# A change to a kernel

A Trainium2 kernel in raw Bass for eight cores. Each change is traced through the code before it is run; then its result is given, and at the end why.

## The inputs

From the reference program:

~~~python
D_MODEL = 1024
BATCH = 16
SEQ = 2048
DEPTH = 2
A_GROUPS = 8
A_GROUP_DIM = D_MODEL // 16
A_DIM = A_GROUPS * A_GROUP_DIM
B_GROUPS = 8
B_GROUP_DIM = D_MODEL // 16
B_DIM = B_GROUPS * B_GROUP_DIM
MIX_DIM = A_DIM + B_DIM
IN_EVEN = 2 * A_DIM + 3 * B_DIM
A_CONV_WIDTH = 31
B_CONV_WIDTH = 3
CHUNK = 128
C_GROUPS = 8
C_GROUP_DIM = D_MODEL // 8
C_DIM = C_GROUPS * C_GROUP_DIM
D_FF = 4 * D_MODEL
N_EVEN = (DEPTH + 1) // 2
N_ODD = DEPTH // 2
RMS_EPS = 1e-6
LN_EPS = 1e-5
kernel_name = "hybrid_conformer_shortconv_gmlp_trunk"
def setup_inputs(seed: int = 0) -> dict:
    key = jax.random.key(seed)
    ks = iter(jax.random.split(key, 32))
    def nrm(shape, scale):
        return jax.random.normal(next(ks), shape, jnp.float32) * scale
    def gain(shape):
        return 1.0 + nrm(shape, 0.02)
    d = D_MODEL
    return {
        "x": nrm((BATCH, SEQ, d), 1.0),
        "ev_norm_g": gain((N_EVEN, d)),
        "ev_w_in": nrm((N_EVEN, d, IN_EVEN), d ** -0.5),
        "ev_conv_a_w": nrm((N_EVEN, A_CONV_WIDTH, A_DIM), A_CONV_WIDTH ** -0.5),
        "ev_conv_a_b": nrm((N_EVEN, A_DIM), 0.02),
        "ev_ln_a_g": gain((N_EVEN, A_DIM)),
        "ev_ln_a_b": nrm((N_EVEN, A_DIM), 0.02),
        "ev_conv_b_w": nrm((N_EVEN, B_CONV_WIDTH, B_DIM), B_CONV_WIDTH ** -0.5),
        "ev_w_out": nrm((N_EVEN, MIX_DIM, d), MIX_DIM ** -0.5),
        "od_norm_g": gain((N_ODD, d)),
        "od_w_in": nrm((N_ODD, d, 2 * C_DIM), d ** -0.5),
        "od_b_in": nrm((N_ODD, 2 * C_DIM), 0.02),
        "od_ln_v_g": gain((N_ODD, C_DIM)),
        "od_ln_v_b": nrm((N_ODD, C_DIM), 0.02),
        "od_w_s": nrm((N_ODD, C_GROUPS, CHUNK, CHUNK), CHUNK ** -0.5),
        "od_b_s": gain((N_ODD, C_GROUPS, CHUNK)),
        "od_w_out": nrm((N_ODD, C_DIM, d), C_DIM ** -0.5),
        "mlp_norm_g": gain((DEPTH, d)),
        "mlp_w1": nrm((DEPTH, d, D_FF), d ** -0.5),
        "mlp_w2": nrm((DEPTH, D_FF, d), D_FF ** -0.5),
        "final_norm_g": gain((d,)),
    }
~~~

## The kernel

This version passes the check below. Parts that the changes do not touch are left out, as marked.

~~~python
import contextlib
from collections import namedtuple
import numpy as np
import concourse.bass as bass
import concourse.mybir as mybir
from concourse.bass_utils import run_bass_kernel_spmd
F32 = mybir.dt.float32
BF16 = mybir.dt.bfloat16
AF = mybir.ActivationFunctionType
ALU = mybir.AluOpType
NCORES = 8
TOK = 4096
T = 1024
NTB = 8
NSLOT = 5
N_MT = 4
RMS_EPS = 1e-6
LN_EPS = 1e-5
SM_G = 0
SM_CB = 40
SM_BU = 52
SM_LNGV = 60
SM_LNBV = 68
SM_CAB = 76
SM_LNG = 92
SM_LNB = 108
SM_N = 124
class Signal:
    def __init__(self, sem, step, known):
        self.sem, self.step, self.known = sem, step, known
        self.n = 0
        self.at = {}
        self.seen = {}
    def done(self, key):
        self.n += self.step
        self.at[key] = self.n
        return self.step
# ... lines 38 to 41 left out
    def news(self, who, key):
        if self.seen.get(who, 0) >= self[key]:
            return False
        self.seen[who] = self[key]
        return True
Step = namedtuple("Step", "do key bank piece buf col", defaults=(None, None, None, None))
UNIQUE = ([("ev_in", c) for c in range(5)] + [("ev_out", d) for d in range(2)]
# ... lines 49 to 59 left out
    for mt in range(N_MT):
# ... lines 61 to 67 left out
class Order:
# ... lines 69 to 71 left out
        self.held = set()
# ... lines 73 to 75 left out
        self.n_sig = 0
        self.n_r = 0
        self.whole()
    def add(self, do, *key, **f):
        self.steps.append(Step(do, (do,) + key, **f))
    def bank(self):
        while True:
            b = self.turn % 8
            self.turn += 1
            if b not in self.held:
                return b
    def take(self, n):
        self.used += n
        return list(range(self.used - n, self.used))
    def load(self, slot, old):
        i = self.loaded
        if i < len(PIECES):
            self.loaded += 1
            self.slot[i] = slot
            self.add("w_in", i, piece=i, buf=slot, col=old)
    def release(self, i):
        self.load(self.slot[i], i)
    def sq(self, n, mt, hf, pr):
        self.add("sq", n, mt, hf, pr)
    def acc(self, n, mt, hf, pr):
        self.add("acc", n, mt, hf, pr)
    def sums(self, n, mt, hf):
        self.add("ss", n, mt, hf, bank=self.bank())
    def rows(self, n, mt, hf, cs=range(8)):
        for c in cs:
            self.add("xw", n, mt, hf, c)
# ... lines 107 to 109 left out
    def squares(self, n, mt, hf, pr):
        self.sq(n, mt, hf, pr)
        if n == 4 and (mt, hf) != (N_MT - 1, 1):
            for c in (2 * pr, 2 * pr + 1):
                self.add("yg", mt, hf, c)
# ... lines 115 to 173 left out
        self.add(do, mt, m, hf, bank=(bs, bv), piece=(ps, pv), buf=self.n_sig % 2)
        self.n_sig += 1
    def glu(self, mt, behind):
        ps, pv = self.take(2)
        self.add("x_halo", mt)
        n = 0
        for hf in range(2):
            for m in range(4):
                self.gated("glu", mt, m, hf, ps, pv)
# ... lines 183 to 194 stand in the diff
        for p in self.gates:
            self.release(p)
# ... lines 197 to 199 left out
    def b_gates(self, mt, m):
        self.add("c_halo", mt, m)
        for hf in range(2):
            self.gated("cv", mt, m, hf, self.pc, self.pbv)
        self.add("c_halo_out", mt, m)
# ... lines 205 to 207 left out
    def b_out(self, mt, m):
        for hf in range(2):
            self.add("bg", mt, m, hf, bank=self.bank(), piece=self.pbg)
    def b_branch(self, mt, m):
# ... lines 212 to 220 stand in the diff
        self.add("ln_var", mt, bank=b)
    def norm_silu(self, mt, m):
# ... lines 223 to 225 left out
    def out(self, mt, first):
# ... lines 227 to 233 left out
        for hf in range(2):
            for d in range(8):
# ... lines 236 to 241 left out
                for go in first.get(n, ()):
                    go()
# ... lines 244 to 277 stand in the diff
    def quadrants(self, mt, m):
        for g in range(4 * m, 4 * m + 4):
# ... lines 280 to 305 left out
    def mixer1(self, mt):
# ... lines 307 to 345 left out
        for hf in range(2):
            for d in range(8):
# ... lines 348 to 351 left out
                self.summed(3, mt, hf, d)
                if hf == 1 and d % 4 == 3:
# ... lines 354 to 379 stand in the diff
            self.out(mt, {1: [lambda: self.acc(4, mt - 1, 1, 3)], 6: [lambda: self.sums(4, mt - 1, 1), lambda: self.fin(mt - 1, 1)]} if mt else {})
            side = {}
            def at(k, fn, *a):
# ... lines 383 to 415 left out
def build_program(known=None):
# ... lines 417 to 419 left out
    dram = lambda n, s, k="ExternalInput", dt=F32: nc.dram_tensor(n, s, dt, kind=k).ap()
    x = dram("x", [N_MT, 2, 128, 8, 512])
    y = dram("y", [N_MT, 2, 128, 8, 512], "ExternalOutput")
    wts = dram("wts", [len(UNIQUE), 128, 4096])
# ... lines 424 to 429 stand in the diff
        h = sb("h", [128, 8, T])
        cols_f = sb("cols_f", [128, 4 * T])
        ring = [sb(f"ring{i}", [128, 4096], BF16) for i in range(NSLOT)]
        sm = sb("sm", [128, SM_N])
# ... lines 434 to 436 left out
        mean1 = sb("mean1", [128, 128])
        eps = sb("eps", [128, 1])
# ... lines 439 to 442 left out
        acc = sb("acc", [128, 2, 512])
        sqt = [sb(f"sqt{i}", [128, 2, 512]) for i in range(2)]
        rs = sb("rs", [128, 2, 512])
        ARENA = 97536
        arena = sb("arena", [128, ARENA // 4])
        banks = [es.enter_context(nc.psum_tensor(f"bank{i}", [128, 512], F32)) for i in range(8)]
        def place(off, n, dt=F32):
            nb = n * (2 if dt == BF16 else 4)
            assert off % 4 == 0 and nb % 4 == 0 and off + nb <= ARENA, (off, nb)
            ap = arena[:, off // 4:(off + nb) // 4]
            return ap.bitcast(BF16) if dt == BF16 else ap
        xnT = cols_f[:].bitcast(BF16).rearrange("p (m t) -> p m t", m=8)
        CW, XO, MO, AO = 38912, 48128, 56576, 72960
# ... lines 456 to 462 stand in the diff
        X = place(XO, 16 * 264, BF16).rearrange("p (g n) -> p g n", g=16)
        sgate = place(XO, 4096, BF16).rearrange("p (i m n) -> p i m n", i=4, m=4)
        mixT = place(MO, 8192, BF16).rearrange("p (m t) -> p m t", m=8)
        aP = place(AO, 4096, BF16).rearrange("p (m s n) -> p m s n", m=4, s=4)
# ... lines 467 to 476 left out
        xn0 = place(81152, 8 * T, BF16).rearrange("p (m t) -> p m t", m=8)
        obuf = [place(81152 + 4096 * i, 1024).rearrange("p (c t) -> p c t", c=2) for i in range(4)]
        stage = place(CW, 8 * 512).rearrange("p (c t) -> p c t", c=8)
        uT = place(0, 8 * T, BF16).rearrange("p (m t) -> p m t", m=8)
        yT = place(16384, 8 * T, BF16).rearrange("p (m t) -> p m t", m=8)
        vhat = place(32768, 8 * 1024, BF16).rearrange("p (b c) -> p b c", b=8)
        svb = [place(49152 + 4096 * i, 1024).rearrange("p (g t) -> p g t", g=8) for i in range(3)]
# ... lines 484 to 489 stand in the diff
        ws_n = place(MO + 10240, 1024, BF16)
        ones_f = place(MO + 12288, 128)
        signals = {}
        def signal(name, step=1):
            signals[name] = Signal(es.enter_context(nc.semaphore(name)), step, known.get(name, {}))
            return signals[name]
        filled = signal("filled")
        squared = signal("squared")
        rooted = signal("rooted")
        gate = signal("gate")
# ... lines 500 to 514 left out
        summed = signal("summed")
        normed = signal("normed")
        hsum = signal("hsum")
        glued = signal("glued")
# ... lines 519 to 527 left out
        blked = signal("blked")
        biased = signal("biased")
        summedp = signal("summedp")
        haloed = signal("haloed")
        centred = signal("centred")
        sumq = signal("sumq")
# ... lines 534 to 544 stand in the diff
        ws_in = signal("ws_in", 16)
        bs_in = signal("bs_in", 16)
# ... lines 547 to 551 left out
        def a_rows(mt, g, n=1):
# ... lines 553 to 557 left out
        def cols(hf):
            return slice(hf * 512, (hf + 1) * 512)
# ... lines 560 to 569 stand in the diff
            def claim(b):
                if b in held:
                    sig_, k = held[b]
                    if sig_.news("pe", k):
                        pe.wait_ge(sig_.sem, sig_[k])
            def weights(i, k, m=None):
                last[i] = k
                if i < 2:
                    if wq_in[i][m].news("pe", i):
                        pe.wait_ge(wq_in[i][m].sem, wq_in[i][m][i])
                elif w_in[slot_of[i]].news("pe", i):
                    pe.wait_ge(w_in[slot_of[i]].sem, w_in[slot_of[i]][i])
                return ring[slot_of[i]]
            def columns_normed(n, mt, hf, c):
# ... lines 584 to 608 stand in the diff
                    claim(b)
                    pe.matmul(banks[b][:], lhsT=mean1[:], rhs=acc[:, 0, :], start=True, stop=True).then_inc(filled.sem, filled.done(k))
# ... lines 611 to 615 left out
                elif do == "w2":
                    _, L, mt, fq, hf, d = k
                    hk = hidden.last([("w1", L, mt, fq, hf, c) for c in range(8)])
                    if hidden.news("pe", hk):
# ... lines 620 to 625 stand in the diff
                    held[b[0]] = (gate, k)
                    by_feature(s.piece[1], k, m, b[1], xn0, hf, n=0, mt=mt)
# ... lines 628 to 680 left out
                elif do == "conv":
                    _, mt, m, pr = k
                    if haloed.news("pe", ("x_halo", mt)):
                        pe.wait_ge(haloed.sem, haloed["x_halo", mt])
                    if mt == 0:
                        if pr == 0:
                            pe.wait_ge(xlaid.sem, xlaid["to_X", mt, m])
# ... lines 688 to 694 stand in the diff
                        i = pr * 2 + gi
# ... lines 696 to 704 left out
                    pe.wait_ge(suma.sem, suma["conv", mt, 3, 1])
                    pe.wait_ge(sumq.sem, sumq["conv", mt, 3, 1])
# ... lines 707 to 711 left out
                    pe.wait_ge(ready.sem, ready["ones"])
# ... lines 713 to 719 left out
        def scalar_program(act):
            sq_into = {}
            rs_user = {}
            sig_keys = []
# ... lines 724 to 737 stand in the diff
                        dst = acc[:]
                        if acc_user is not None and filled.news("act", acc_user):
                            act.wait_ge(filled.sem, filled[acc_user])
                        acc_user = ("ss", n, mt, hf)
                    else:
                        dst = sqt[pr % 2][:]
                        if pr % 2 in sq_into:
# ... lines 745 to 757 stand in the diff
                        if sg.news("act", ku):
# ... lines 759 to 769 left out
                    act.wait_ge(filled.sem, filled[k])
# ... lines 771 to 776 stand in the diff
                    act.activation(out=h[:, c, cols(hf)], in_=h[:, c, cols(hf)], func=AF.Copy,
                                   scale=sm[:, SM_G + 32 + c:SM_G + 33 + c]).then_inc(ygained.sem, ygained.done(k))
                elif do == "xg":
                    _, n, mt, hf, c = k
                    if n == 1 and mt == 0 and hf == 0 and c == 0:
                        act.wait_ge(sm_in.sem, sm_in["sm"])
                    act.wait_ge(hsum.sem, hsum[("out" if n == 1 else "od"), mt, hf, c])
                    act.activation(out=xnT[:, c, cols(hf)], in_=h[:, c, cols(hf)], func=AF.Copy,
# ... lines 785 to 797 stand in the diff
                elif do == "conv":
# ... lines 799 to 801 left out
                            act.wait_ge(xlaid.sem, xlaid["to_X", mt, 3])
                            act.wait_ge(xlaida.sem, xlaida["to_X", mt, 3])
                            act.wait_ge(sm_in.sem, sm_in["sm"])
# ... lines 805 to 821 left out
                    act.activation(out=ln_v, in_=ln_v, func=AF.Ln).then_inc(lnroot.sem, lnroot.done(k + ("ln",)))
                    act.wait_ge(lnroot.sem, lnroot[k + ("ln",)])
# ... lines 824 to 882 left out
        def vector_program(dve):
            relu_keys = []
            for s in ORDER:
                do, k, b = s.do, s.key, s.bank
                if do == "consts":
                    dve.memset(mean1[:], 1.0 / 1024).then_inc(blked.sem, blked.done("mean1"))
                    dve.memset(eps[:], RMS_EPS).then_inc(blked.sem, blked.done("eps"))
                    dve.memset(blk[:], 0.0).then_inc(blked.sem, blked.done("zero"))
# ... lines 891 to 899 stand in the diff
                        dve.wait_ge(summed.sem, summed["acc", n, mt, hf, pr - 1])
                    dve.tensor_tensor(out=acc[:], in0=acc[:], in1=sqt[pr % 2][:], op=ALU.add).then_inc(summed.sem, summed.done(k))
                    if pr == 3:
                        dve.wait_ge(summed.sem, summed[k])
                        dve.tensor_tensor(out=acc[:, 0, :], in0=acc[:, 0, :], in1=acc[:, 1, :],
# ... lines 905 to 918 stand in the diff
                elif do == "w1":
# ... lines 920 to 929 left out
                elif do in ("out", "out_b", "w2", "od"):
# ... lines 931 to 938 left out
                        before = ("w2", 0, k[1], 3, hf, d)
# ... lines 940 to 947 stand in the diff
                            dve.wait_ge(ended.sem, ended["fin", mt - 1, hf, d])
# ... lines 949 to 967 left out
                        dve.wait_ge(tapped.sem, tapped["taps", mt, m - 2, 4])
# ... lines 969 to 974 left out
                    dve.wait_ge(glued.sem, glued["cv", mt, m, 1])
# ... lines 976 to 989 left out
                        dve.wait_ge(tapped.sem, tapped["taps", mt, m, 4])
                    dve.tensor_tensor(out=by_phase(mixT[:, 4 + m, cols(hf)]), in0=by_phase(banks[b][:]),
                                      in1=half_cols(cc[m % 2], hf), op=ALU.mult).then_inc(gated.sem, gated.done(k))
                elif do == "to_mixT":
# ... lines 994 to 997 left out
                    dve.tensor_copy(out=mixT[32 * i:32 * i + 32, m, :].rearrange("p (b s n) -> p b s n", b=8, s=4)[:, :, 0, :],
# ... lines 999 to 1005 stand in the diff
                                            in_=aP[32 * i:32 * i + 32, m, q, :]).then_inc(xlaid.sem, xlaid.done(k))
# ... lines 1007 to 1016 left out
                        dve.wait_ge(suma.sem, suma["conv", mt, m - 1, 1])
# ... lines 1018 to 1043 left out
                        dve.wait_ge(suma.sem, suma["conv", mt, m, 1])
# ... lines 1045 to 1053 left out
                        dve.wait_ge(sm_in.sem, sm_in["sm"])
# ... lines 1055 to 1105 left out
                elif do == "fin" and k[1:3] == (N_MT - 1, 1):
# ... lines 1107 to 1111 left out
                    dve.scalar_tensor_tensor(out=h[:, c, cols(hf)], in0=h[:, c, cols(hf)], scalar=sm[:, SM_G + 32 + c:SM_G + 33 + c],
                                             in1=rs[:, hf, :], op0=ALU.mult, op1=ALU.mult).then_inc(finished.sem, finished.done(k))
        def pool_program(pool):
# ... lines 1115 to 1141 stand in the diff
                        if filled.news("pool", ("sp", mt - 1, 7, 1)):
                            pool.wait_ge(filled.sem, filled["sp", mt - 1, 7, 1])
                    pool.dma_start(out=cw[s.buf].rearrange("p i q n -> p (i q n)"),
# ... lines 1145 to 1151 stand in the diff
                        pool.wait_ge(summedp.sem, summedp["acc", n, mt, hf, pr - 1])
                    pool.tensor_tensor(out=acc[:], in0=acc[:], in1=sqt[pr % 2][:], op=ALU.add).then_inc(summedp.sem, summedp.done(k))
# ... lines 1154 to 1163 left out
                            pool.wait_ge(filled.sem, filled["sp", mt - 1, 7, 1])
# ... lines 1165 to 1173 left out
                        pool.wait_ge(tapped.sem, tapped["taps", mt, m - 2, 4])
# ... lines 1175 to 1183 left out
                    pool.wait_ge(glued.sem, glued["cv", mt, m, 1])
# ... lines 1185 to 1198 left out
                            pool.wait_ge(xlaid.sem, xlaid["to_X", mt, 3])
                            pool.wait_ge(xlaida.sem, xlaida["to_X", mt, 3])
# ... lines 1201 to 1211 left out
                    pool.memset(ones_f, 1.0).then_inc(ready.sem, ready.done("ones"))
# ... lines 1213 to 1231 left out
                elif do == "y":
# ... lines 1233 to 1236 left out
                    for hb in range(2):
                        pool.wait_ge(sved.sem, sved["sp", mt, tb, hb])
                        pool.tensor_tensor(out=yT[:, hb * 4:hb * 4 + 4, tb * 128:(tb + 1) * 128], in0=svb[s.buf][:, hb * 4:hb * 4 + 4, :],
                                           in1=uT[:, hb * 4:hb * 4 + 4, tb * 128:(tb + 1) * 128], op=ALU.mult).then_inc(ys.sem, ys.done(k))
# ... lines 1241 to 1249 stand in the diff
                    sp.wait_ge(filled.sem, filled["out", 0, 1, 7])
                    sp.dma_start(out=ws_f, in_=bigc[:, 1024:2048].rearrange("p (g t) -> p g t", g=8)).then_inc(ws_in.sem, ws_in.done("ws"))
                    sp.dma_start(out=bs_bc, in_=bigc[:, 2048:3072].rearrange("p (g t) -> p g t", g=8)).then_inc(bs_in.sem, bs_in.done("bs"))
# ... lines 1253 to 1262 left out
                        sp.wait_ge(filled.sem, filled["sp", mt - 1, 7, 1])
                        sp.wait_ge(ys.sem, ys["y", mt - 1, 7])
                        sp.wait_ge(normed.sem, normed["xw", 0, mt, 1, 7])
                    sp.wait_ge(glued.sem, glued["glu", mt, 2 * pr + 1, 1])
# ... lines 1267 to 1279 left out
                        sp.wait_ge(filled.sem, filled["conv", mt - 1, 3, 1])
# ... lines 1281 to 1323 left out
def _pack_inputs(inp):
    pc = lambda v, n: np.asarray(v, np.float32).reshape(n, 128).T
    qc = lambda v: np.tile(np.asarray(v, np.float32).reshape(16, 32).T, (4, 1))
    pos = _pos()
    sm = np.zeros((128, SM_N), np.float32)
# ... lines 1329 to 1340 left out
    big = np.zeros((128, 3072), np.float32)
# ... lines 1342 to 1345 left out
    caw = np.asarray(inp["ev_conv_a_w"][0], np.float32).reshape(31, 16, 32)
    cwt = np.zeros((4, 32, 16, 9, 4, 32), np.float32)
    ch = np.arange(32)
    for s in range(4):
        for j in range(4):
            for q in range(9):
# ... lines 1352 to 1357 stand in the diff
        if u[0] == "w1":
            b = np.asarray(inp["mlp_w1"][u[1]], np.float32)[:, u[2] * 512:(u[2] + 1) * 512]
# ... lines 1360 to 1362 left out
            b = np.asarray(full[u[0]], np.float32)[:, u[1] * 512:(u[1] + 1) * 512]
        if u[0] == "od_in" and u[1] >= 2:
# ... lines 1365 to 1371 stand in the diff
        _CACHE["nc"] = build_program()[0]
    return _CACHE["nc"]
# ... lines 1374 to 1383 left out
    back = np.empty((NCORES, N_MT, 2, 4, 128, 8, 128), np.float32)
    back[:, :, :, :, pos] = out.transpose(0, 1, 2, 5, 6, 4, 3)
    return back.reshape(16, 2048, 1024)
~~~

## The check

Each version is built for the chip and then run in the instruction-level simulator with its race detector on. The run must end, and the outputs must be finite and agree with the reference within bounds. A version can fail by a data race, a semaphore race, a deadlock, NaN or inf, wrong values, a read of memory that it has not written, or a refusal by the build. The simulator fills memory that was never written with NaN and refuses most reads of bytes that still belong to an earlier tile. The race detector takes semaphore waits and drains, with what follows from them, as order. Queue order serves between TensorE's matmuls and transposes, except in the row-tile case below; on another engine it does not order a compute instruction's write after an earlier compute instruction's read, whatever the distance. It also counts as data races, when nothing orders them, two engines on one PSUM bank and 32-partition quadrant, reads included; two matmuls from different row tiles of one tiling mode into one bank and quadrant; and two Pool instructions in which different Q7 cores both read or both write the same 16 partitions, the cores being counted from each operand's start partition. A wait on an engine's compute instruction covers its earlier compute instructions. Most reads of SBUF or PSUM bytes last written under another tensor's name are refused, padding included.

## Change 1, to the kernel above

~~~diff
--- before.py
+++ after.py
@@ -183,12 +183,8 @@
                 n += 1
                 for go in behind.get(n, ()):
                     go()
-                if mt and hf == 1 and m % 2 == 1:
+                if hf == 1 and m % 2 == 1:
                     self.add("to_x", mt, m // 2)
-                if mt == 0 and hf == 1 and m:
-                    self.add("to_X", mt, m - 1)
-        if mt == 0:
-            self.add("to_X", mt, 3)
         self.gates = (ps, pv)
         self.pc, self.pbv, self.pbg = self.take(3)
     def free_gates(self):
@@ -212,9 +208,9 @@
         self.b_in(mt, m)
         self.b_out(mt, m)
     def conv(self, mt, m, pr):
-        self.add("conv", mt, m, pr, bank=self.bank(), buf=m % 3 if mt == 0 else 0)
+        self.add("conv", mt, m, pr, bank=self.bank(), buf=m if mt == 0 else 0)
     def load_cw(self, mt, m):
-        self.add("cw_in", mt, m, buf=m % 3 if mt == 0 else 0)
+        self.add("cw_in", mt, m, buf=m if mt == 0 else 0)
     def ln_sums(self, mt):
         b = self.bank()
         self.add("ln_mm", mt, bank=b)
@@ -244,34 +240,79 @@
                 if hf == 1 and d % 4 == 3:
                     self.release(p2[d // 4])
     def alone(self, mt):
-        self.glu(mt, {1: [lambda: self.sq(0, 0, 1, 0), lambda: self.sq(0, 0, 1, 1), lambda: self.acc(0, 0, 1, 1)],
-                      2: [lambda: self.sq(0, 0, 1, 2), lambda: self.acc(0, 0, 1, 2), lambda: self.sq(0, 0, 1, 3), lambda: self.acc(0, 0, 1, 3)],
-                      3: [lambda: self.sums(0, 0, 1), lambda: self.rows(0, 0, 1)]})
-        for m in range(4):
+        ps, pv = self.take(2)
+        self.add("x_halo", mt)
+        def squares(qt):
+            for pr in range(4):
+                self.add("q_sq", qt, pr)
+                if pr:
+                    self.add("q_acc", qt, pr)
+        def normed(qt):
+            self.add("q_ss", qt, bank=self.bank())
+            for c in range(8):
+                self.add("q_xw", qt, c)
+        def gate(m, qt):
+            self.add("q_glu", m, qt, bank=(self.bank(), self.bank()), piece=(ps, pv), buf=self.n_sig % 4)
+            self.n_sig += 1
+        def to_X(m):
+            self.add("to_X", mt, m)
+        squares(0)
+        normed(0)
+        squares(1)
+        gate(0, 0)
+        normed(1)
+        gate(1, 0)
+        gate(0, 1)
+        gate(1, 1)
+        gate(2, 0)
+        gate(2, 1)
+        squares(2)
+        gate(3, 0)
+        normed(2)
+        gate(3, 1)
+        squares(3)
+        gate(0, 2)
+        normed(3)
+        gate(1, 2)
+        gate(0, 3)
+        gate(1, 3)
+        to_X(0)
+        gate(2, 2)
+        gate(2, 3)
+        to_X(1)
+        gate(3, 2)
+        to_X(2)
+        gate(3, 3)
+        to_X(3)
+        self.gates = (ps, pv)
+        self.pc, self.pbv, self.pbg = self.take(3)
+        def conv(m):
             self.conv(mt, m, 0)
             self.conv(mt, m, 1)
-            if m == 0:
-                self.load_cw(mt, 3)
-                self.free_gates()
+        conv(0)
+        self.free_gates()
+        conv(1)
         self.b_gates(mt, 0)
+        conv(2)
+        self.add("taps", mt, 0)
+        conv(3)
+        self.b_gates(mt, 1)
         self.ln_sums(mt)
-        self.add("taps", mt, 0)
+        self.b_out(mt, 0)
+        self.add("taps", mt, 1)
         self.norm_silu(mt, 0)
-        self.b_out(mt, 0)
-        self.b_gates(mt, 1)
+        self.b_gates(mt, 2)
         self.quadrants(mt, 0)
         self.norm_silu(mt, 1)
-        self.add("taps", mt, 1)
         self.b_out(mt, 1)
-        self.b_gates(mt, 2)
+        self.add("taps", mt, 2)
+        self.b_gates(mt, 3)
         self.quadrants(mt, 1)
         self.norm_silu(mt, 2)
-        self.add("taps", mt, 2)
         self.b_out(mt, 2)
-        self.b_gates(mt, 3)
+        self.add("taps", mt, 3)
         self.quadrants(mt, 2)
         self.norm_silu(mt, 3)
-        self.add("taps", mt, 3)
         self.b_out(mt, 3)
         self.quadrants(mt, 3)
         self.free_in()
@@ -354,26 +395,24 @@
                     self.release(p2[d // 4])
     def whole(self):
         for pr in range(4):
-            self.add("x_in", 0, 0, pr)
+            self.add("q_in", 0, pr)
         self.add("sm_in")
+        self.add("consts")
+        self.add("cw_make", 0)
         for m in range(4):
             for i in range(2):
                 self.add("wq_in", i, m, piece=i)
         self.loaded = 2
         self.slot = {0: 0, 1: 1}
-        for pr in range(4):
-            self.add("x_in", 0, 1, pr)
-        self.add("consts")
-        for m in range(3):
-            self.load_cw(0, m)
-        for i in range(2, NSLOT):
-            self.load(i, None)
-        for pr in range(4):
-            self.sq(0, 0, 0, pr)
-            if pr:
-                self.acc(0, 0, 0, pr)
-        self.sums(0, 0, 0)
-        self.rows(0, 0, 0)
+        for qt in (1, 2, 3):
+            for pr in range(4):
+                self.add("q_in", qt, pr)
+        self.add("cw_make", 1)
+        self.load(2, None)
+        self.load(3, None)
+        self.load_cw(0, 2)
+        self.load_cw(0, 3)
+        self.load(4, None)
         self.alone(0)
         for mt in range(N_MT):
             more = mt + 1 < N_MT
@@ -424,6 +463,7 @@
     smallp = dram("smallp", [128, SM_N])
     bigc = dram("bigc", [128, 3072])
     convw = dram("convw", [128, 4 * 4608])
+    convv = dram("convv", [128, 288])
     ws_scr = dram("ws_scr", [128, 1024], "Internal", BF16)
     with contextlib.ExitStack() as es:
         sb = lambda name, shape, dt=F32: es.enter_context(nc.sbuf_tensor(name, shape, dt))
@@ -456,7 +496,7 @@
         hid = [place(16384 * i, 8 * T, BF16).rearrange("p (m t) -> p m t", m=8) for i in range(2)]
         rbuf = [place(32768 + 2048 * i, 512) for i in range(3)]
         cw = [ap.rearrange("p (i q n) -> p i q n", i=4, q=9)
-              for ap in (place(CW, 4608, BF16), place(20512, 4608, BF16), cols_f[:, 0:2304].bitcast(BF16))]
+              for ap in (place(CW, 4608, BF16), place(20512, 4608, BF16), cols_f[:, 0:2304].bitcast(BF16), place(MO, 4608, BF16))]
         cc = [place(4096 * i, 1024).rearrange("p (s n) -> p s n", s=4) for i in range(2)]
         sig = [place(8192 + 2048 * i, 512) for i in range(2)]
         cgP = [place(12288 + 4112 * i, 1028).rearrange("p (s n) -> p s n", s=4) for i in range(2)]
@@ -484,6 +524,8 @@
         vbuf = [place(61440 + 4096 * i, 1024) for i in range(2)]
         vtmp = [place(69632 + 2048 * i, 512) for i in range(2)]
         b_v = place(73728, 1024)
+        cv_f = place(MO + 10240, 288).rearrange("p (m n) -> p m n", m=2)
+        eye4 = place(MO + 12288, 128).rearrange("p (s n) -> p s n", s=4)
         ws_f = place(MO, 1024).rearrange("p (g t) -> p g t", g=8)
         bs_bc = place(MO + 4096, 1024).rearrange("p (g t) -> p g t", g=8)
         ws_t = place(MO + 8192, 512).rearrange("p (g t) -> p g t", g=4)
@@ -534,11 +576,16 @@
         ys = signal("ys")
         ready = signal("ready")
         vroot = signal("vroot")
-        x_in = [[signal(f"x_in{i}_{p}", 16) for p in range(4)] for i in range(2)]
+        x_in = [[signal(f"x_in{i}_{p}", 16) for p in range(4)] for i in range(4)]
+        made = signal("made")
+        madep = signal("madep")
+        eyed = signal("eyed")
+        eye_of = signal("eye_of")
+        cv_in = signal("cv_in", 16)
         st_in = signal("st_in", 16)
         w_in = [signal(f"w_in{i}", 16) for i in range(NSLOT)]
         wq_in = [[signal(f"wq_in{i}_{m}", 16) for m in range(4)] for i in range(2)]
-        cw_in = [signal(f"cw_in{i}", 16) for i in range(3)]
+        cw_in = [signal(f"cw_in{i}", 16) for i in range(4)]
         x_at = [signal(f"x_at{i}", 16) for i in range(2)]
         mix_at = signal("mix_at", 16)
         sm_in = signal("sm_in", 16)
@@ -560,10 +607,22 @@
         def h_done(n, mt, hf, pr):
             d = 2 * pr + 1
             return (("out", mt, hf, d), ("w2", 0, mt, 3, hf, d), ("od", mt, hf, d), ("w2", 1, mt, 3, hf, d))[n - 1]
+        def quarter(qt):
+            return slice(qt * 256, (qt + 1) * 256)
         def half_cols(ap, hf):
             return ap.rearrange("p s (b n) -> p s b n", n=32)[:, :, 4 * hf:4 * hf + 4, :]
+        def quarter_cols(ap, qt):
+            return ap.rearrange("p s (b n) -> p s b n", n=32)[:, :, 2 * qt:2 * qt + 2, :]
         def by_phase(ap):
-            return ap.rearrange("p (b s n) -> p s b n", b=4, s=4)
+            return ap.rearrange("p (b s n) -> p s b n", s=4, n=32)
+        def q_part(ap, qt):
+            return ap[..., (qt % 2) * 256:(qt % 2) * 256 + 256]
+        def q_sig(i):
+            return sig[i % 2][:, (i // 2) * 256:(i // 2) * 256 + 256]
+        def cw_part(m, i):
+            return (cw[m][:, i].rearrange("p q (j n) -> p (q j) n", n=32),
+                    cv_f[:, m, 36 * i:36 * i + 36].unsqueeze(2).to_broadcast([128, 36, 32]),
+                    eye4[:, 0, :].unsqueeze(1).to_broadcast([128, 36, 32]))
         def tensor_program(pe):
             held = {}
             last = {}
@@ -584,25 +643,26 @@
                 if n in (1, 3):
                     if scaled.news("pe", ("xg", n, mt, hf, c)):
                         pe.wait_ge(scaled.sem, scaled["xg", n, mt, hf, c])
+                elif n == 0 and mt == 0:
+                    if normed.news("pe", ("q_xw", 2 * hf + 1, c)):
+                        pe.wait_ge(normed.sem, normed["q_xw", 2 * hf + 1, c])
                 elif normed.news("pe", ("xw", n, mt, hf, c)):
                     pe.wait_ge(normed.sem, normed["xw", n, mt, hf, c])
-            def by_feature(i, k, m, b, src, hf, kcs=range(8), start=True, stop=True, n=None, mt=None):
+            def by_feature(i, k, m, b, src, hf, kcs=range(8), start=True, stop=True, n=None, mt=None, at=None, into=slice(None)):
                 w = weights(i, k, m).rearrange("p (m k n) -> p m k n", m=4, k=8)
                 if start:
                     claim(b)
                 for kc in kcs:
                     if n is not None:
                         columns_normed(n, mt, hf, kc)
-                    r = pe.matmul(banks[b][:], lhsT=w[:, m, kc, :], rhs=src[:, kc, cols(hf)],
+                    r = pe.matmul(banks[b][:, into], lhsT=w[:, m, kc, :], rhs=src[:, kc, at or cols(hf)],
                                   start=start and kc == kcs[0], stop=stop and kc == kcs[-1])
                 r.then_inc(filled.sem, filled.done(k))
             for s in ORDER:
                 do, k, b = s.do, s.key, s.bank
                 if do == "ss":
                     _, n, mt, hf = k
-                    if n == 0 and mt == 0 and hf == 0:
-                        pe.wait_ge(blked.sem, blked["mean1"])
-                    if n == 0 and mt > 0:
+                    if n == 0:
                         pe.wait_ge(summedp.sem, summedp["fold", n, mt, hf])
                     else:
                         pe.wait_ge(summed.sem, summed["fold", n, mt, hf])
@@ -620,6 +680,28 @@
                         pe.wait_ge(hidden.sem, hidden[hk])
                     by_feature(s.piece, k, d % 4, b, hid[fq % 2], hf)
                     held[b] = (hsum, k)
+                elif do == "q_ss":
+                    qt = k[1]
+                    if qt == 0:
+                        pe.wait_ge(blked.sem, blked["mean1"])
+                    pe.wait_ge(summed.sem, summed["q_fold", qt])
+                    claim(b)
+                    pe.matmul(banks[b][:, 0:256], lhsT=mean1[:], rhs=q_part(acc[:, 0, :], qt), start=True, stop=True).then_inc(filled.sem, filled.done(k))
+                    held[b] = (rooted, k + ("ln",))
+                elif do == "q_glu":
+                    _, m, qt = k
+                    for half in range(2):
+                        claim(b[half])
+                        w = weights(s.piece[half], k, m).rearrange("p (m k n) -> p m k n", m=4, k=8)
+                        for kc in range(8):
+                            if normed.news("pe", ("q_xw", qt, kc)):
+                                pe.wait_ge(normed.sem, normed["q_xw", qt, kc])
+                            r = pe.matmul(banks[b[half]][:, 0:256], lhsT=w[:, m, kc, :], rhs=xn0[:, kc, quarter(qt)],
+                                          start=kc == 0, stop=kc == 7)
+                        kd = k if half else k + ("s",)
+                        r.then_inc(filled.sem, filled.done(kd))
+                    held[b[0]] = (gate, k)
+                    held[b[1]] = (glued, k)
                 elif do in ("glu", "cv"):
                     _, mt, m, hf = k
                     by_feature(s.piece[0], k + ("s",), m, b[0], xn0, hf, n=0, mt=mt)
@@ -688,7 +770,11 @@
                             pe.wait_ge(xlaida.sem, xlaida["to_X", mt, m])
                     elif x_at[m // 2].news("pe", ("to_x", mt, m // 2)):
                         pe.wait_ge(x_at[m // 2].sem, x_at[m // 2]["to_x", mt, m // 2])
-                    if cw_in[s.buf].news("pe", ("cw_in", mt, m)):
+                    if mt == 0 and m == 0:
+                        pe.wait_ge(made.sem, made["cw_make", 0, 2 * pr + 1])
+                    elif mt == 0 and m == 1:
+                        pe.wait_ge(madep.sem, madep["cw_make", 1, 2 * pr + 1])
+                    elif cw_in[s.buf].news("pe", ("cw_in", mt, m)):
                         pe.wait_ge(cw_in[s.buf].sem, cw_in[s.buf]["cw_in", mt, m])
                     claim(b)
                     for gi in range(2):
@@ -724,14 +810,14 @@
             acc_user = None
             for s in ORDER:
                 do, k, b = s.do, s.key, s.bank
-                if do == "sq":
+                if do == "consts":
+                    act.dma_start(out=cv_f, in_=convv.rearrange("p (m n) -> p m n", m=2)).then_inc(cv_in.sem, cv_in.done("cv"))
+                elif do == "sq":
                     _, n, mt, hf, pr = k
                     src = h
-                    if n == 0 and mt > 0:
+                    if n == 0:
                         act.wait_ge(st_in.sem, st_in["stage_in", mt, hf])
                         src = stage
-                    elif n == 0:
-                        act.wait_ge(x_in[hf][pr].sem, x_in[hf][pr]["x_in", mt, hf, pr])
                     else:
                         act.wait_ge(hsum.sem, hsum[h_done(n, mt, hf, pr)])
                     if pr == 0:
@@ -745,13 +831,11 @@
                             sg, ku = sq_into[pr % 2]
                             if sg.news("act", ku):
                                 act.wait_ge(sg.sem, sg[ku])
-                        sq_into[pr % 2] = (summedp if n == 0 and mt > 0 else summed, ("acc", n, mt, hf, pr))
+                        sq_into[pr % 2] = (summedp if n == 0 else summed, ("acc", n, mt, hf, pr))
                     part_ = src[:, 2 * pr:2 * pr + 2, :] if src is stage else src[:, 2 * pr:2 * pr + 2, cols(hf)]
                     act.activation(out=dst, in_=part_, func=AF.Square).then_inc(squared.sem, squared.done(k))
                 elif do == "ss":
                     _, n, mt, hf = k
-                    if n == 0 and mt == 0 and hf == 0:
-                        act.wait_ge(blked.sem, blked["eps"])
                     home = (n == 1, hf)
                     if home in rs_user:
                         sg, ku = rs_user[home]
@@ -771,6 +855,33 @@
                     act.activation(out=f, in_=banks[b][:], func=AF.Ln, bias=eps[:, 0:1], scale=1.0).then_inc(rooted.sem, rooted.done(k + ("ln",)))
                     act.wait_ge(rooted.sem, rooted[k + ("ln",)])
                     act.activation(out=f, in_=f, func=AF.Exp, scale=-0.5).then_inc(rooted.sem, rooted.done(k))
+                elif do == "q_sq":
+                    _, qt, pr = k
+                    act.wait_ge(x_in[qt][pr].sem, x_in[qt][pr]["q_in", qt, pr])
+                    if pr == 0:
+                        if qt >= 2:
+                            act.wait_ge(filled.sem, filled["q_ss", qt - 2])
+                    elif pr == 3:
+                        act.wait_ge(summed.sem, summed["q_acc", qt, 1])
+                    elif qt >= 2:
+                        act.wait_ge(summed.sem, summed["q_acc", qt - 2, 2 if pr == 2 else 3])
+                    act.activation(out=q_part(sqt[pr % 2] if pr else acc, qt), in_=h[:, 2 * pr:2 * pr + 2, quarter(qt)],
+                                   func=AF.Square).then_inc(squared.sem, squared.done(k))
+                elif do == "q_ss":
+                    qt = k[1]
+                    f = q_part(rs[:, qt // 2, :], qt)
+                    if qt == 0:
+                        act.wait_ge(blked.sem, blked["eps"])
+                    act.wait_ge(filled.sem, filled[k])
+                    act.activation(out=f, in_=banks[b][:, 0:256], func=AF.Ln, bias=eps[:, 0:1], scale=1.0).then_inc(rooted.sem, rooted.done(k + ("ln",)))
+                    act.wait_ge(rooted.sem, rooted[k + ("ln",)])
+                    act.activation(out=f, in_=f, func=AF.Exp, scale=-0.5).then_inc(rooted.sem, rooted.done(k))
+                elif do == "q_glu":
+                    act.wait_ge(filled.sem, filled[k + ("s",)])
+                    if len(sig_keys) >= 4:
+                        act.wait_ge(glued.sem, glued[sig_keys[-4]])
+                    sig_keys.append(k)
+                    act.activation(out=q_sig(s.buf), in_=banks[b[0]][:, 0:256], func=AF.Sigmoid).then_inc(gate.sem, gate.done(k))
                 elif do == "yg":
                     _, mt, hf, c = k
                     act.wait_ge(squared.sem, squared["sq", 4, mt, hf, c // 2])
@@ -785,13 +896,14 @@
                                    scale=sm[:, SM_G + 8 * n + c:SM_G + 8 * n + c + 1]).then_inc(scaled.sem, scaled.done(k))
                 elif do in ("glu", "cv"):
                     act.wait_ge(filled.sem, filled[k + ("s",)])
-                    if len(sig_keys) >= 2 and glued.news("act", sig_keys[-2]):
-                        act.wait_ge(glued.sem, glued[sig_keys[-2]])
+                    back = sig_keys[-1] if k == ("cv", 0, 0, 0) else sig_keys[-2]
+                    if glued.news("act", back):
+                        act.wait_ge(glued.sem, glued[back])
                     sig_keys.append(k)
                     act.activation(out=sig[s.buf], in_=banks[b[0]][:], func=AF.Sigmoid if do == "glu" else AF.Copy).then_inc(gate.sem, gate.done(k))
                 elif do == "to_X":
                     _, mt, m = k
-                    act.wait_ge(glued.sem, glued["glu", mt, m, 1])
+                    act.wait_ge(glued.sem, glued["q_glu", m, 3])
                     for i in range(4):
                         act.activation(out=X[96:128, 4 * m + i, 8:264], in_=aP[32 * i:32 * i + 32, m, 3, :],
                                        func=AF.Copy).then_inc(xlaida.sem, xlaida.done(k))
@@ -891,9 +1003,43 @@
                     dve.wait_ge(blked.sem, blked["zero"])
                     for q in range(4):
                         dve.memset(blk[32 * q:32 * q + 32, 32 * q:32 * q + 32], 1.0 / 512).then_inc(blked.sem, blked.done("blk"))
+                elif do == "cw_make" and k[1] == 0:
+                    dve.wait_ge(eyed.sem, eyed["eye4"])
+                    dve.tensor_tensor(out=eye4[:, 0:2], in0=eye4[:, 0:2], in1=eye4[:, 2:4], op=ALU.add).then_inc(eye_of.sem, eye_of.done("two"))
+                    dve.wait_ge(eye_of.sem, eye_of["two"])
+                    dve.tensor_tensor(out=eye4[:, 0], in0=eye4[:, 0], in1=eye4[:, 1], op=ALU.add).then_inc(eye_of.sem, eye_of.done("eye"))
+                    dve.wait_ge(eye_of.sem, eye_of["eye"])
+                    dve.wait_ge(cv_in.sem, cv_in["cv"])
+                    for i in range(4):
+                        dst, vals, eye = cw_part(0, i)
+                        dve.tensor_tensor(out=dst, in0=vals, in1=eye, op=ALU.mult).then_inc(made.sem, made.done(k + (i,)))
+                elif do == "q_acc":
+                    _, qt, pr = k
+                    a = q_part(acc, qt)
+                    dve.wait_ge(squared.sem, squared["q_sq", qt, pr])
+                    if pr > 1:
+                        dve.wait_ge(summed.sem, summed["q_acc", qt, pr - 1])
+                    dve.tensor_tensor(out=a, in0=a, in1=q_part(sqt[pr % 2], qt), op=ALU.add).then_inc(summed.sem, summed.done(k))
+                    if pr == 3:
+                        dve.wait_ge(summed.sem, summed[k])
+                        dve.tensor_tensor(out=a[:, 0, :], in0=a[:, 0, :], in1=a[:, 1, :], op=ALU.add).then_inc(summed.sem, summed.done(("q_fold", qt)))
+                elif do == "q_xw":
+                    _, qt, c = k
+                    if qt == 0 and c == 0:
+                        dve.wait_ge(sm_in.sem, sm_in["sm"])
+                    if c == 0:
+                        dve.wait_ge(rooted.sem, rooted["q_ss", qt])
+                    dve.scalar_tensor_tensor(out=xn0[:, c, quarter(qt)], in0=h[:, c, quarter(qt)], scalar=sm[:, SM_G + c:SM_G + c + 1],
+                                             in1=q_part(rs[:, qt // 2, :], qt), op0=ALU.mult, op1=ALU.mult).then_inc(normed.sem, normed.done(k))
+                elif do == "q_glu":
+                    _, m, qt = k
+                    dve.wait_ge(filled.sem, filled[k])
+                    dve.wait_ge(gate.sem, gate[k])
+                    dve.tensor_tensor(out=quarter_cols(aP[:, m], qt), in0=by_phase(banks[b[1]][:, 0:256]), in1=by_phase(q_sig(s.buf)),
+                                      op=ALU.mult).then_inc(glued.sem, glued.done(k))
                 elif do == "acc":
                     _, n, mt, hf, pr = k
-                    if n == 0 and mt > 0:
+                    if n == 0:
                         continue
                     dve.wait_ge(squared.sem, squared["sq", n, mt, hf, pr])
                     if pr > 1:
@@ -905,14 +1051,12 @@
                                           op=ALU.add).then_inc(summed.sem, summed.done(("fold", n, mt, hf)))
                 elif do == "xw":
                     _, n, mt, hf, c = k
-                    if n == 0 and mt == 0 and hf == 0 and c == 0:
-                        dve.wait_ge(sm_in.sem, sm_in["sm"])
                     if n == 0 and mt >= 2 and hf == 0 and c == 0:
                         for i in range(4):
                             dve.wait_ge(y_out[i].sem, y_out[i]["fin", mt - 2, 1, 2 * i + 1])
                     if rooted.news("dve", ("ss", n, mt, hf)):
                         dve.wait_ge(rooted.sem, rooted["ss", n, mt, hf])
-                    src = stage[:, c, :] if n == 0 and mt > 0 else h[:, c, cols(hf)]
+                    src = stage[:, c, :] if n == 0 else h[:, c, cols(hf)]
                     dst = xn0 if n == 0 else xnT
                     dve.scalar_tensor_tensor(out=dst[:, c, cols(hf)], in0=src, scalar=sm[:, SM_G + 8 * n + c:SM_G + 8 * n + c + 1],
                                              in1=factors(n, hf), op0=ALU.mult, op1=ALU.mult).then_inc(normed.sem, normed.done(k))
@@ -940,8 +1084,9 @@
                     else:
                         mt = k[1]
                         before = None
-                        if mt == 0 and x_in[hf][d // 2].news("dve", ("x_in", mt, hf, d // 2)):
-                            dve.wait_ge(x_in[hf][d // 2].sem, x_in[hf][d // 2]["x_in", mt, hf, d // 2])
+                        if mt == 0 and d % 2 == 0:
+                            for qt in (2 * hf, 2 * hf + 1):
+                                dve.wait_ge(x_in[qt][d // 2].sem, x_in[qt][d // 2]["q_in", qt, d // 2])
                         if mt:
                             if xs_in[hf].news("dve", ("xs_in", mt, hf)):
                                 dve.wait_ge(xs_in[hf].sem, xs_in[hf]["xs_in", mt, hf])
@@ -999,7 +1144,7 @@
                                     in_=sgate[0:32, i, m, :].rearrange("p (b n) -> p b n", b=8)).then_inc(laid.sem, laid.done(k))
                 elif do == "to_X":
                     _, mt, m = k
-                    dve.wait_ge(glued.sem, glued["glu", mt, m, 1])
+                    dve.wait_ge(glued.sem, glued["q_glu", m, 3])
                     for i in range(4):
                         for q in range(3):
                             dve.tensor_copy(out=X[32 * q:32 * q + 32, 4 * m + i, 8:264],
@@ -1115,27 +1260,35 @@
             for s in ORDER:
                 do, k, b = s.do, s.key, s.bank
                 if do == "consts":
+                    pool.memset(eye4, 1.0).then_inc(eyed.sem, eyed.done("ones"))
+                    pool.wait_ge(eyed.sem, eyed["ones"])
+                    pool.affine_select(out=eye4, in_=eye4, pattern=[[32, 4], [1, 32]], compare_op=ALU.is_equal, fill=0.0, base=0,
+                                       channel_multiplier=-1).then_inc(eyed.sem, eyed.done("eye4"))
                     pool.memset(mhalf[:], -0.5).then_inc(ready.sem, ready.done("mhalf"))
+                elif do == "cw_make" and k[1] == 1:
+                    pool.wait_ge(eye_of.sem, eye_of["eye"])
+                    pool.wait_ge(cv_in.sem, cv_in["cv"])
+                    pool.wait_ge(normed.sem, normed["q_xw", 0, 7])
+                    for i in range(4):
+                        dst, vals, eye = cw_part(1, i)
+                        pool.tensor_tensor(out=dst, in0=vals, in1=eye, op=ALU.mult).then_inc(madep.sem, madep.done(k + (i,)))
                 elif do == "wq_in":
                     i, m = k[1], k[2]
                     if i == 0 and m == 0:
-                        for pr in range(3):
-                            pool.wait_ge(x_in[0][pr].sem, x_in[0][pr]["x_in", 0, 0, pr])
+                        for pr in range(2):
+                            pool.wait_ge(x_in[0][pr].sem, x_in[0][pr]["q_in", 0, pr])
                     src = wts[UNIQUE.index(PIECES[i])][:, m * 1024:(m + 1) * 1024]
                     pool.dma_start(out=ring[i][:, m * 1024:(m + 1) * 1024], in_=src).then_inc(wq_in[i][m].sem, wq_in[i][m].done(i))
                 elif do == "w_in":
                     i = s.piece
+                    if i == 2:
+                        pool.wait_ge(x_in[3][0].sem, x_in[3][0]["q_in", 3, 0])
                     if s.col is not None and filled.news("pool", ("piece", s.col)):
                         pool.wait_ge(filled.sem, filled["piece", s.col])
                     pool.dma_start(out=ring[s.buf][:], in_=wts[UNIQUE.index(PIECES[i])]).then_inc(w_in[s.buf].sem, w_in[s.buf].done(i))
                 elif do == "cw_in":
                     _, mt, m = k
-                    if mt == 0 and m == 0:
-                        for pr in range(4):
-                            pool.wait_ge(x_in[1][pr].sem, x_in[1][pr]["x_in", 0, 1, pr])
-                    elif mt == 0 and m == 3:
-                        pool.wait_ge(filled.sem, filled["conv", 0, 0, 1])
-                    elif mt and m:
+                    if mt and m:
                         pool.wait_ge(filled.sem, filled["conv", mt, m - 1, 1])
                     elif mt:
                         pool.wait_ge(normed.sem, normed["xw", 0, mt, 1, 7])
@@ -1145,7 +1298,7 @@
                                    in_=convw[:, m * 4608:(m + 1) * 4608]).then_inc(cw_in[s.buf].sem, cw_in[s.buf].done(k))
                 elif do == "acc":
                     _, n, mt, hf, pr = k
-                    if n or mt == 0:
+                    if n:
                         continue
                     pool.wait_ge(squared.sem, squared["sq", n, mt, hf, pr])
                     if pr > 1:
@@ -1241,9 +1394,14 @@
         def sync_program(sp):
             for s in ORDER:
                 do, k, b = s.do, s.key, s.bank
-                if do == "x_in":
-                    _, mt, hf, pr = k
-                    sp.dma_start(out=h[:, 2 * pr:2 * pr + 2, cols(hf)], in_=x[mt, hf, :, 2 * pr:2 * pr + 2, :]).then_inc(x_in[hf][pr].sem, x_in[hf][pr].done(k))
+                if do == "q_in":
+                    _, qt, pr = k
+                    if qt == 1 and pr == 0:
+                        sp.wait_ge(x_in[0][3].sem, x_in[0][3]["q_in", 0, 3])
+                    if qt == 2 and pr == 0:
+                        sp.wait_ge(wq_in[1][2].sem, wq_in[1][2][1])
+                    sp.dma_start(out=h[:, 2 * pr:2 * pr + 2, quarter(qt)],
+                                 in_=x[0, qt // 2, :, 2 * pr:2 * pr + 2, (qt % 2) * 256:(qt % 2) * 256 + 256]).then_inc(x_in[qt][pr].sem, x_in[qt][pr].done(k))
                 elif do == "sm_in":
                     sp.dma_start(out=sm[:], in_=smallp).then_inc(sm_in.sem, sm_in.done("sm"))
                 elif do == "spatial_in":
@@ -1352,6 +1510,14 @@
                 k = 4 * (q - 8) + s - j + 30
                 if 0 <= k < 31:
                     cwt[s, ch, :, q, j, ch] = caw[k].T
+    cv = np.zeros((4, 32, 16, 9, 4), np.float32)
+    for s in range(4):
+        for j in range(4):
+            for q in range(9):
+                k = 4 * (q - 8) + s - j + 30
+                if 0 <= k < 31:
+                    cv[s, :, :, q, j] = caw[k].T
+    cv = np.ascontiguousarray(cv.reshape(128, 576)[:, 0:288])
     full = {"ev_in": inp["ev_w_in"][0], "ev_out": inp["ev_w_out"][0], "od_in": inp["od_w_in"][0], "od_out": inp["od_w_out"][0]}
     wts = np.empty((len(UNIQUE), 128, 4096), np.float32)
     for i, u in enumerate(UNIQUE):
@@ -1365,7 +1531,7 @@
             wts[i] = b.reshape(8, 128, 512).transpose(1, 0, 2).reshape(128, 4096)
         else:
             wts[i] = b.reshape(8, 128, 4, 128).transpose(1, 2, 0, 3).reshape(128, 4096)
-    return {"wts": wts, "smallp": sm, "bigc": big, "convw": cwt.reshape(128, 4 * 4608)}
+    return {"wts": wts, "smallp": sm, "bigc": big, "convw": cwt.reshape(128, 4 * 4608), "convv": cv}
 _CACHE = {}
 def _prog():
     if "nc" not in _CACHE:
~~~

### Trace

1. The hunks, in diff order:
   - `glu` loses its mt=0 `to_X` part.
   - `conv`/`load_cw` take `buf=m` for mt=0.
   - `alone` becomes quarter steps `q_sq, q_acc, q_ss, q_xw, q_glu`, with conv and B work interleaved anew.
   - `whole` issues `q_in`, `cw_make`, weights and `cw_in` 2 and 3.
   - New DRAM `convv`; a fourth `cw` at MO; `cv_f` at MO+10240 and `eye4` at MO+12288.
   - `x_in` grows to 4×4 semaphores; new `made, madep, eyed, eye_of, cv_in`.
   - Helpers `quarter`, `q_part`, `q_sig`, `cw_part`; a generic `by_phase`.
   - PE, ACT, DVE, Pool and SP branches for these; the host packs `convv`.

2. Generated taps: are they the values `convw` held? `affine_select` with pattern `[[32, 4], [1, 32]]` and multiplier -1 keeps 1.0 where 32s+n = p. The two adds fold s, so `eye4[:,0]` is 1 where n = p mod 32. The host's `cv[s,:,:,q,j] = caw[k].T` has partition s·32+ch and free index g·36+q·4+j. `[:, 0:288]` is g 0..7, so `cv_f[:, m, 36i:36i+36]` is g=4m+i. The destination, 9×128 viewed as 36×32, has column (q,j,n), as `cwt[s,ch,g,q,j,ch]` has. The product gives the same diagonal, rounded to bf16 on write. Each operand is SBUF and legal on DVE and Pool; 4 × 36 × 32 = 4608 elements fill one `cw`.

3. Order inside that construction. `eyed` is 1 after the memset, Pool waits for 1, and the select makes 2. DVE waits for 2, then `eye_of` 1, then 2, with a wait between each. Both makers wait on `cv_in` (16, ACT's DMA) and on `eye_of["eye"]`. PE `conv` 0 waits `made[..., 2*pr+1]`: pr=0 reads i=0,1 and waits for i=1; pr=1 waits for i=3. `conv` 1 does the same with `madep`; 2 and 3 use `cw_in[2]` and `cw_in[3]`. Every reader has its wait.

4. Does `cw[3]` at MO collide with mixT? It spans MO..MO+9216, so mixT rows 0..3 and half of row 4; `cv_f` lies in row 5 and `eye4` in row 6. Row 4 is written by DVE's `bg` for m=0. That step uses a PE bank filled after `conv(3)` in ORDER, and a wait on PE's later instruction covers its earlier ones. Row 5 comes with `b_out(1)`, row 6 with `b_out(2)`; PE's conv 1 has waited on `madep` long before. Rows 0..3 need `norm_silu`, which follows `ln_mm`, after `conv(3)`. All are one tensor, `arena`, so the name does not change.

5. `cw[1]` at 20512..29728 is live until `conv(0,1,1)`. The first `b_gates` comes after `conv(1)`, and its `cc`, `sig`, `cgP` end at 20512. Some buffers in lines 467 to 476 are left out; any taps scratch there is written after `glued["cv",...]`, which follows PE's later matmul, so conv 1 is finished.

6. Squares by quarter. qt=0: pr 0 writes `acc` half 0; pr 1 `sqt[1]`; pr 2 `sqt[0]`; pr 3 `sqt[1]` after `q_acc(0,1)`. qt=1 takes the other halves. qt=2: pr 0 waits `filled["q_ss",0]`; pr 1 waits `q_acc(0,3)`, the last reader of `sqt[1]`; pr 2 waits `q_acc(0,2)`; pr 3 waits `q_acc(2,1)`. qt=3 mirrors qt=1. DVE waits on each square, and the wait for pr 1 covers pr 0. The fold waits on `q_acc` 3 before reading `a[:,1]`. No reader or writer is left loose.

7. Does the later `sq` path miss a wait, now that `acc_user`, `sq_into` and `rs_user` start empty? ACT itself waited on `filled` of every `q_ss` before reading its bank, which covers PE's reads of `acc`. It also waited on `glued` of later gates, which covers DVE's `q_acc` and `q_xw` reads. Closed by those unconditional waits.

8. `sig` slots. The 16 gates give buf 0,1,2,3 repeated; `q_sig` 0 and 2 are halves of `sig[0]`. Each gate from the fifth on waits `glued[sig_keys[-4]]`. The first `cv` has n_sig=16, so buf 0, a full `sig[0]` holding gates 12 and 14. Its wait is on `sig_keys[-1]`, gate 15, covering both. The next `cv` takes `sig[1]` with `sig_keys[-2]`, again gate 15. The seam holds.

9. PSUM. `q_glu` claims two banks and frees them by `gate` (ACT's read) and `glued` (DVE's read); `q_ss` frees by the Ln that reads it. Each bank has one reader, and a reuse claims it first. Each 256-column group starts with `start` at kc=0 in a bank of its own, so the zero region the Trainium skill describes on its PSUM page clears no other open group.

10. Layout: `by_phase` on 256 gives b=2, s=4, n=32; on 512, b=4 as earlier. `quarter_cols` takes blocks 2qt, 2qt+1 of 8, and `half_cols` 4 of 8, consistent. The `x` slice `(qt % 2) * 256` in half `qt // 2` matches `quarter(qt)`. `cv` waits `q_xw` 2hf+1, covering 2hf. `out` for mt=0 waits on both quarters at each even d.

11. Deadlock? SP's `q_in` 2 waits `wq_in[1][2]`, issued by Pool after `x_in[0][0..1]`. Pool's `cw_make` 1 waits `q_xw(0,7)`, which needs only quarter 0, `sm_in`, and DVE's `cw_make` 0; none needs a later Pool step. Pool's `w_in` 2 waits `x_in[3][0]`, from SP after weights already issued. `q_glu` 0 reads pieces 0 and 1 only. `q_sq(2)` comes after `q_ss(0)`. The `to_X` calls follow `gate(m,3)` for each m. `taps(m)` precedes `b_out(m)` for all four. No cycle.

12. B-branch reorder: `cc[m%2]`. `b_gates(2)` and `taps(2)` reuse slot 0 after `b_out(0)`; `b_gates(3)` and `taps(3)` slot 1 after `b_out(1)`. The taps wait on `glued["cv",...]`, a DVE instruction after that `bg`. Holds.

13. Builder risk: the new lines use `ap[..., a:b]` on a tensor handle, `unsqueeze`, `to_broadcast` and `affine_select`; nothing printed speaks against them. About 14 semaphores are added, and the total cannot be formed.

14. Weighing: no fault came out. The riskiest new access is the full-width write of `sig[0]` by the first `cv`, closed by `back = sig_keys[-1] if k == ("cv", 0, 0, 0)`. Next is `cw[3]` under mixT, closed by `conv(3)` preceding `b_out(0)` on PE. The forecast is a pass, with some doubt from the left-out buffers and the builder calls.

Verdict before the run: it passes the check (chance of passing: 82 in 100).

### Result

The version passed the check. It also gave the right result on a Trainium2 chip.

## Why change 1 passed

A near version failed with a data race:

~~~text
PsumBankConflict: PSUM bank conflict (core 0): Activation READ(bank1) and the earlier PE WRITE(bank1) both use PSUM bank 1, partitions 0-31, and nothing orders them: the earlier instruction is PE instruction #17 and engine Activation is only synchronized with PE instructions through #9.
Prior Instruction I-74 :  PE Matmult out=[dt.float32@bank1_set+256:[[512, 128], [1, 256]]] in=[dt.bfloat16@arena_set+47744:[[48768, 128], [1, 256]], dt.bfloat16@ring1_set+896:[[4096, 128], [1, 128]]] start_tensor_calc=False stop_tensor_calc=True tile_size=(128, 128) tile_position=(0, 0)  update:S[filled]++1
[cut]
~~~

From that version to this one (the hunks that bear on the fault; one other is left out):

~~~diff
--- before.py
+++ after.py
@@ -253,5 +253,5 @@
                 self.add("q_xw", qt, c)
         def gate(m, qt):
-            self.add("q_glu", m, qt, bank=self.bank(), piece=(ps, pv), buf=self.n_sig % 4)
+            self.add("q_glu", m, qt, bank=(self.bank(), self.bank()), piece=(ps, pv), buf=self.n_sig % 4)
             self.n_sig += 1
         def to_X(m):
@@ -691,15 +691,16 @@
                 elif do == "q_glu":
                     _, m, qt = k
-                    claim(b)
                     for half in range(2):
+                        claim(b[half])
                         w = weights(s.piece[half], k, m).rearrange("p (m k n) -> p m k n", m=4, k=8)
                         for kc in range(8):
                             if normed.news("pe", ("q_xw", qt, kc)):
                                 pe.wait_ge(normed.sem, normed["q_xw", qt, kc])
-                            r = pe.matmul(banks[b][:, half * 256:(half + 1) * 256], lhsT=w[:, m, kc, :], rhs=xn0[:, kc, quarter(qt)],
+                            r = pe.matmul(banks[b[half]][:, 0:256], lhsT=w[:, m, kc, :], rhs=xn0[:, kc, quarter(qt)],
                                           start=kc == 0, stop=kc == 7)
                         kd = k if half else k + ("s",)
                         r.then_inc(filled.sem, filled.done(kd))
-                    held[b] = (glued, k)
+                    held[b[0]] = (gate, k)
+                    held[b[1]] = (glued, k)
                 elif do in ("glu", "cv"):
                     _, mt, m, hf = k
@@ -881,5 +882,5 @@
                         act.wait_ge(glued.sem, glued[sig_keys[-4]])
                     sig_keys.append(k)
-                    act.activation(out=q_sig(s.buf), in_=banks[b][:, 0:256], func=AF.Sigmoid).then_inc(gate.sem, gate.done(k))
+                    act.activation(out=q_sig(s.buf), in_=banks[b[0]][:, 0:256], func=AF.Sigmoid).then_inc(gate.sem, gate.done(k))
                 elif do == "yg":
                     _, mt, hf, c = k
~~~

The easiest place to break was the gate's PSUM. ACT starts its Sigmoid on `filled[k + ("s",)]`, while PE goes on to the second half's eight matmuls. The passing version gives each half its own bank with `bank=(self.bank(), self.bank())`: ACT reads `banks[b[0]]` while PE writes `banks[b[half]]` with half 1, and `claim(b[half])` guards each reuse.

The near version had one `self.bank()` and wrote `half * 256:(half + 1) * 256`. Its message fits the first gate by count: one `q_ss` matmul, eight for half 0 (through #9), eight for half 1 (through #17). I-74 writes bank1 at +256 from ring1 at +896, which is kc=7 of the second half. ACT's other instruction is cut off; by the code it is the Sigmoid, the one ACT read of the gate's bank, whose wait on `filled[k + ("s",)]` reaches only #9.

The rule is in the message and in the Trainium skill's PSUM page: two engines on one bank and quadrant conflict, even at disjoint columns. That page measured the collision on trn2; no chip run of the near version is shown.

The trace in hindsight. The forecast was right. Step 9 decided it: two banks per gate, freed by `gate` and by `glued`, one reader each. Its zero-region remark is true but is not what the near version broke.

The recounts hold: 4608 elements per `cw`, 16 gates, 14 added semaphores, cgP ending at 20512.

Step 5 rested on left-out buffers (lines 467 to 476), and step 13 on the builder calls and an unformed semaphore total. The pass settles that the build takes the calls and the semaphores, and shows no race in this run from those buffers. Step 14 ranked the first `cv`'s write of `sig[0]` as riskiest; the near version's fault lay in the PSUM of step 9 instead.

To carry over. When a step fills PSUM in two parts and another engine reads after waiting only for the first, check that the second part goes to a different bank or quadrant or is ordered with that read, because unordered accesses to disjoint columns of one bank and quadrant still conflict.
